# A change to a kernel

A Trainium2 kernel in raw Bass. Each change is traced through the code before it is run; then its result is given, and at the end why.

## The inputs

From the reference program:

~~~python
D_MODEL = 1024
BATCH = 1
SEQ = 256
DEPTH = 1
HEAD_DIM = 64
FOX_HEADS = 8
SWA_HEADS = 8
SWA_KV_HEADS = 2
SWA_GROUP = SWA_HEADS // SWA_KV_HEADS
WINDOW = 128
Q_BLOCK = 128
ROPE_THETA = 10000.0
N_GROUPS = 8
EXPERTS_PER_GROUP = 8
N_EXPERTS = N_GROUPS * EXPERTS_PER_GROUP
TOP_K = 2
D_EXPERT = D_MODEL // 2
MOE_BLOCK = 128
EPS = 1e-6
FOX_W = FOX_HEADS * HEAD_DIM
SWA_W = SWA_HEADS * HEAD_DIM
SWA_KV_W = SWA_KV_HEADS * HEAD_DIM
IN_SPLITS = (FOX_W, FOX_W, FOX_W, FOX_HEADS, SWA_W, SWA_KV_W, SWA_KV_W, D_MODEL, D_MODEL)
N_IN = sum(IN_SPLITS)
SPLIT_POINTS = tuple(int(v) for v in np.cumsum(IN_SPLITS)[:-1])
DEPTH_2 = 2
N_MIXERS = 2
N_MIX_HEADS = 12
W_MIX = N_MIX_HEADS * HEAD_DIM
N_MEM_HEADS = 4
W_MEM = N_MEM_HEADS * HEAD_DIM
N_MEM = 256
GMLP_CHUNK = 128
MOBA_BLOCK = 256
MOBA_TOPK = 3
MOBA_Q_BLOCK = 64
D_FF = int(math.ceil(8 * D_MODEL / 3 / 256) * 256)
ALPHA = (2.0 * DEPTH_2) ** 0.25
BETA = (8.0 * DEPTH_2) ** -0.25
LN_EPS = 1e-5
def setup_inputs(seed=0):
    out = dict(first_inputs(seed))
    for name, value in second_inputs(seed + 1).items():
        if name != "x":
            out[name + "_2"] = value
    return out
def setup_inputs(seed=0):
    import zlib
    import numpy as np
    out = dict(_drawn_inputs(seed))
    spreads = {}
    factors = {'b_gate': 4.441,
     'attn_sinks': 3.377,
     'b_group': 3.717,
     'b_expert': 4.104,
     'a_ln_v_g_2': 94.012,
     'a_ln_v_b_2': 94.418,
     'a_b_s_2': 9.187,
     'mem_2': 2.851,
     'w_mem_kv_2': 2.765}
    for name, (base, spread) in spreads.items():
        noise = np.random.default_rng([zlib.crc32(name.encode()), seed]).standard_normal(out[name].shape)
        drawn = base * np.exp(spread * noise) if base else spread * noise
        out[name] = __import__('jax').numpy.asarray(drawn.astype(out[name].dtype))
    for name, factor in factors.items():
        out[name] = (out[name] * factor).astype(out[name].dtype)
    return out
~~~

## The kernel

This version passes the check below. Parts that the changes do not touch are left out, as marked.

~~~python
import math
import numpy as np
import concourse.bass as bass
from concourse import mybir
F32 = mybir.dt.float32
F32R = mybir.dt.float32r
I32 = mybir.dt.int32
U32 = mybir.dt.uint32
ALU = mybir.AluOpType
ACT = mybir.ActivationFunctionType
X = mybir.AxisListType.X
P = 128
D = 1024
S = 256
KT = D // P
# ... lines 16 to 19 left out
ARENA = 49096
# ... lines 21 to 28 left out
SCALE = 0.125
# ... lines 30 to 36 left out
class Signal:
    def __init__(self, nc, name):
        self.sem = nc.alloc_semaphore(name)
        self.n = 0
        self.at = {}
    def up(self, *points, by=1):
        self.n += by
        for point in points:
            self.at[point] = self.n
        return self.sem, by
    def of(self, point):
        return self.sem, self.at[point] if Signal.counted else self.at.get(point, 0)
    def now(self):
        return self.sem, self.n
    counted = False
class Blank:
    def then_inc(self, *a):
        return self
# ... lines 55 to 57 left out
class Lane:
    def __init__(self, eng):
        self.eng = eng
        self.seen = {}
    def wait_ge(self, sem, value):
        if value > self.seen.get(sem.name, 0):
            self.seen[sem.name] = value
            if self.eng is not None:
                self.eng.wait_ge(sem, value)
    def dma_start(self, *a, **k):
        return BLANK if self.eng is None else self.eng.dma_start(*a, **k)
class TensorLane(Lane):
    def __init__(self, eng):
        super().__init__(eng)
        self.matmul, self.transpose = (blank, blank) if eng is None else (eng.matmul, eng.transpose)
# ... lines 73 to 76 left out
class ScalarLane(Lane):
    def __init__(self, eng):
        super().__init__(eng)
        self.copy, self.activation = (blank, blank) if eng is None else (eng.copy, eng.activation)
class VectorLane(Lane):
    def __init__(self, eng):
        super().__init__(eng)
        if eng is None:
            self.tensor_copy = self.tensor_tensor = self.tensor_scalar = self.scalar_tensor_tensor = blank
            self.tensor_reduce = self.reciprocal = self.max = self.max_index = self.bn_stats = self.bn_aggr = blank
        else:
            self.tensor_copy, self.tensor_tensor = eng.tensor_copy, eng.tensor_tensor
            self.tensor_scalar, self.scalar_tensor_tensor = eng.tensor_scalar, eng.scalar_tensor_tensor
            self.tensor_reduce, self.reciprocal = eng.tensor_reduce, eng.reciprocal
            self.max, self.max_index = eng.max, eng.max_index
            self.bn_stats, self.bn_aggr = eng.bn_stats, eng.bn_aggr
class PoolLane(Lane):
    def __init__(self, eng):
        super().__init__(eng)
        if eng is None:
            self.memset = self.affine_select = self.iota = self.tensor_tensor = blank
        else:
            self.memset, self.affine_select = eng.memset, eng.affine_select
            self.iota, self.tensor_tensor = eng.iota, eng.tensor_tensor
class Memory:
    def __init__(self, nc):
        self.nc = nc
        self.banks = [nc.alloc_psum_tensor(f"bank{i}", [P, 512], F32) for i in range(8)]
        self.small = nc.alloc_sbuf_tensor("small", [P, 768], F32)
        self.s_at, self.tinies, self.views = 0, {}, {}
    def sb(self, name, cols, dt=F32):
        return self.nc.alloc_sbuf_tensor(name, [P, cols], dt)
    def open_arena(self):
        self.base = (self.nc.sbuf_base + 31) // 32 * 32
# ... lines 111 to 121 left out
    def tiny(self, name, n=1):
        if name not in self.tinies:
            o = self.s_at
            self.s_at += n
            assert self.s_at <= 768
            self.tinies[name] = self.small[:, o:o + n]
        return self.tinies[name]
class Bank:
    def __init__(self, t, was):
        self.t, self.was = t, was
class Psum:
    def __init__(self, tensors):
        self.tensors, self.free = tensors, list(range(8))
        self.emptied = [None] * 8
        self.where = {}
    def take(self, key, signal, point, hold=False):
# ... lines 138 to 150 left out
    def of(self, key):
        return self.tensors[self.where[key]]
# ... lines 153 to 158 left out
def cols(w, at, n=S):
    return (lambda t: by_cols(t, n)), w[:, at:at + n].rearrange("(c p) n -> p c n", p=P), KT * n
# ... lines 161 to 164 left out
class Weights:
    def __init__(self, m, chunks, begin, loaded, s_hi, s_lo, s_used, split=0):
        self.raw_, self.hi_, self.lo_ = m.raw, m.hi, m.lo
        self.chunks, self.begin, self.loaded = chunks, begin, loaded
        self.s_hi, self.s_lo, self.s_used = s_hi, s_lo, s_used
        self.n_hi = self.n_lo = self.split = split
        self.at = 0
# ... lines 172 to 200 left out
class Stream:
    def __init__(self, m, chunks, loaded, s_hi, s_lo, s_used):
        self.raw, self.lo, self.hi = m.raw_b, m.lo_b, m.hi_b
        self.chunks, self.loaded = chunks, loaded
        self.s_hi, self.s_lo, self.s_used = s_hi, s_lo, s_used
        self.n_hi = self.n_lo = self.at = 0
# ... lines 207 to 224 left out
    def lower(self, dve, n):
        for i in range(self.n_lo, min(n, len(self.chunks))):
            dve.wait_ge(*self.s_hi.of(i))
            dve.tensor_tensor(self.lo[i % NRAW], self.raw[i % NRAW], self.hi[i % NH].bitcast(F32),
                              ALU.subtract).then_inc(*self.s_lo.up(i))
# ... lines 230 to 236 left out
class Job:
    def __init__(self, m, name, heads, qt, nkt, rows_of, score, value, mask, ready, put, sinks=None):
        self.name, self.heads, self.qt, self.nkt, self.width = name, heads, qt, nkt, P * nkt
        self.score, self.value, self.mask, self.ready, self.put, self.sinks = score, value, mask, ready, put, sinks
        self.nm, self.sm, self.rc = (m.tiny(f"{w}_{name}", heads) for w in ("nm", "sm", "rc"))
        per = 512 // self.width
        self.opened = {}
        self.units = [row[i:i + per] for i in range(0, heads // 2, per) for row in rows_of]
        self.groups = [(k * PER_BANK, min(PER_BANK, heads - k * PER_BANK)) for k in range(-(-heads // PER_BANK))]
class Put:
    def __init__(self, first, dst, after=()):
        self.first, self.dst, self.after = first, dst, after
# ... lines 249 to 256 left out
def memory_map(nc):
# ... lines 258 to 260 left out
    m.tri, m.tri_x = sb("tri", 2 * P), sb("tri_x", P)
# ... lines 262 to 264 left out
    m.kvmem, m.wsT = sb("kvmem", 4 * 512), sb("wsT", 12 * P)
# ... lines 266 to 274 left out
    late = ARENA - 648
# ... lines 276 to 283 left out
    m.hT = [region(f"hT{i}", KT * S, m.free if i == 0 else None, F32R) for i in range(2)]
# ... lines 285 to 293 left out
    m.gates = region("gates", 16 * S, after_pj)
    m.qsT, m.ksT = region("qsT", 4 * S), region("ksT", S)
    at = m.top
    m.pb_a = [region(f"p_a{i}", 512) for i in range(4)]
    m.ptb_a = [region(f"pt_a{i}", 512) for i in range(2)]
    m.osb_a = [region(f"o_a{i}", 512) for i in range(2)]
    m.cq = region("cq", S)
    m.rt = region("rt", 304)
# ... lines 302 to 305 left out
    m.rot, m.ck = m.wsT[:, 0:2 * 640], m.kvmem[:, :]
    m.ckv = m.ck.rearrange("p (h s) -> p h s", h=8)
# ... lines 308 to 341 left out
    mix = side + 6 * S + 2 * D
# ... lines 343 to 347 left out
    m.fT = [[region(f"f{i}{j}", 2 * S, mix if i + j == 0 else None, F32R) for j in range(2)] for i in range(3)]
    m.qb = region("qb", 6 * S, side)
    m.kb, m.vb = region("kb", 6 * S, mix), region("vb", 2 * WM)
    return m
class Signals:
    def __init__(self, nc):
        self.nc, self.by_name, self.round_end = nc, {}, None
        self.ring_a = [Signal(nc, f"s_a_ring{i}") for i in range(NR)]
        self.ring_m = [Signal(nc, f"s_m_ring{i}") for i in range(NS + 1)]
        self.ring_b = [Signal(nc, f"s_b_ring{i}") for i in range(NRAW)]
# ... lines 358 to 362 left out
        return [s for n, s in self.by_name.items() if n[0:2] in ("m_", "r_")] + self.ring_m
    def restart(self):
# ... lines 365 to 372 stand in the diff
        for job in jobs:
            for k in range(len(job.groups)):
                self.out_at[job.name, k] = n_out + len(self.out_at)
        self.end, self.n_out = base + len(self.units), n_out + len(self.out_at)
        (self.s_score, self.s_masked, self.s_peak, self.s_exps, self.s_p_turned, self.s_p_out, self.s_value,
         self.s_o_out, self.s_o_turned, self.s_o_hi, self.s_o_lo) = (s[n + tag] for n in (
             "score", "masked", "peak", "exps", "p_turned", "p_out", "value", "o_out", "o_turned", "o_hi", "o_lo"))
    def steps(self):
        return range(len(self.units) + 4)
    def last(self, u):
        job, hs = self.units[u]
        return hs is job.units[-1]
    def ripe(self, step):
# ... lines 386 to 392 stand in the diff
        if step % 2 == 0 and step < len(a.units):
            two = a.units[step:step + 2]
            bs = [ps.take(("score", a.base + step + i), *((a.s_exps if job.mask is None else a.s_masked), a.base + step + i))
# ... lines 396 to 401 left out
            for i in range(len(two[0][1])):
                parts = [job.score(hs[i], job.qt, w) for _, hs in two]
                for k in range(len(parts[0])):
                    for b, part in zip(bs, parts):
# ... lines 406 to 408 left out
            last.then_inc(*a.s_score.up(a.base + step))
        for go in fill.get(step, ()):
# ... lines 411 to 449 left out
def act_attend(act, ps, a, fill):
    for step in [*a.steps(), len(a.units) + 4]:
        if step % 2 == 0 and step < len(a.units):
            for u in range(step, min(step + 2, len(a.units))):
# ... lines 454 to 462 left out
                for i, h in enumerate(hs):
                    last = act.activation(p3[:, i, :], src[:, i, :], ACT.Exp, bias=job.nm[:, h:h + 1],
                                          scale=SCALE if job.mask is None else 1.0, accum_out=job.sm[:, h:h + 1])
# ... lines 466 to 469 left out
        for go in fill.get(step, ()):
# ... lines 471 to 478 left out
def dve_attend(dve, ps, a, fill):
    for step in [*a.steps(), len(a.units) + 4]:
# ... lines 481 to 510 left out
        for go in fill.get(step, ()):
# ... lines 512 to 520 left out
        for job, k in a.ripe(step):
# ... lines 522 to 528 left out
            dve.tensor_tensor(l3[at], ps.of(("o turned", n))[:, 0:nh * 64].rearrange("p (c s) -> p c s", s=P),
                              h3[at].bitcast(F32), ALU.subtract).then_inc(*a.s_o_lo.up(n, (job.name, k)))
        if 0 <= step - 3 < len(a.units) and a.last(step - 3):
# ... lines 532 to 541 left out
            for k, (h0, nh) in enumerate(job.groups):
# ... lines 543 to 545 left out
                dve.tensor_tensor(a.o[n % 2][:, 0:nh * 64].rearrange("p (h d) -> p h d", h=nh),
                                  ps.of(("o", n))[:, 0:nh * 64].rearrange("p (h d) -> p h d", h=nh),
                                  rc[:, h0:h0 + nh].unsqueeze(2).broadcast_to([P, nh, 64]), ALU.mult).then_inc(
                                      *a.s_o_out.up(n))
class Program:
    def __init__(self, nc, T, m, s):
        self.nc, self.T, self.m, self.s = nc, T, m, s
        live = Signal.counted
        self.pe = TensorLane(nc.tensor if live else None)
        self.act = ScalarLane(nc.scalar if live else None)
        self.dve = VectorLane(nc.vector if live else None)
        self.pool = PoolLane(nc.gpsimd if live else None)
        self.sp = Lane(nc.sync if live else None)
        self.lanes = (self.pe, self.act, self.dve, self.pool, self.sp)
        self.ps = Psum(m.banks)
        self.first_plan()
        self.round_plan()
        self.last_plan()
# ... lines 564 to 576 stand in the diff
        def fox_score(h, qt, width):
            r = rows64(h % 2)
            return [(qT3[r, h // 2, qt * P:(qt + 1) * P], kT3[r, h // 2, 0:width]),
                    (m.cq[r, qt * P:(qt + 1) * P], m.ckv[r, h, 0:width])]
# ... lines 581 to 583 left out
        jobs = [Job(m, f"fox{qt}", 8, qt, qt + 1, by_parity(8), fox_score,
                    lambda h, kt: self.vf3[:, kt, h * 64:h * 64 + 64], m.m_fox[:, P:] if qt == 0 else m.m_fox[:, :],
                    lambda: [(s["evicted"], "k1"), (s["forget"], "all")], Put(0, m.oT)) for qt in range(2)]
        jobs += [Job(m, f"swa{qt}", 8, qt, qt + 1, [[0, 1, 2, 3], [4, 5, 6, 7]], swa_score,
# ... lines 588 to 595 stand in the diff
        for t in range(2):
            sp.dma_start(m.x3[:, t, :], T["x"][0, t * P:(t + 1) * P, :]).then_inc(*s[f"x{t}"].up("in", by=16))
        for i in range(NR):
            self.w_a.load(sp, i)
        n = 0
        for w, k in ((T["b_gate"], 16), (T["ln_mix_g_2"], 16), (T["ln_mix_b_2"], 16), (T["ln_ffn_g_2"], 16),
# ... lines 602 to 604 left out
            sp.dma_start(m.vrow[n:n + k, :], flat.rearrange("(a p) -> a p", p=P)).then_inc(*s["vrow"].up("all", by=16))
# ... lines 606 to 608 left out
        sp.dma_start(self.bfb, T["b_forget"][0].partition_broadcast(P)).then_inc(*s["biases"].up("all", by=16))
        sp.dma_start(self.sinkb, T["attn_sinks"][0].partition_broadcast(P)).then_inc(*s["biases"].up("all", by=16))
        for dst, src in ((m.wr3[:, :, 0:8], T["w_group"][0].rearrange("(p c) n -> p c n", c=KT)),
# ... lines 612 to 615 left out
            sp.dma_start(dst, src).then_inc(*s["router"].up("all", by=16))
# ... lines 617 to 619 left out
        def free(i):
# ... lines 621 to 628 left out
            if i == 2:
                sp.wait_ge(*s["used"].of("gated"))
                sp.wait_ge(*s["mT_hi"].of("all"))
                sp.wait_ge(*s["mT"].of("all"))
        free(1)
        self.load_m(sp, 1)
        sp.wait_ge(*s["value"].of(self.attended))
# ... lines 636 to 638 left out
        sp.wait_ge(*s["o_turned"].of(self.mix.n_out - 1))
# ... lines 640 to 643 left out
    def pool_first(self):
        pool, m, s = self.pool, self.m, self.s
        own = s["pool_a"]
        def filled(name=None):
            return own.up(name or own.n)
        pool.memset(self.warm_in, 1.0).then_inc(*own.up("warm"))
        pool.memset(m.ident[:, :], 0.0).then_inc(*filled())
        pool.wait_ge(*own.now())
        pool.affine_select(out=m.ident[:, :], in_=m.ident[:, :], compare_op=ALU.not_equal, fill=1.0, base=0,
                           pattern=[[-1, P]], channel_multiplier=1).then_inc(*own.up("ident"))
        for w, value in ((m.ones, 1.0), (m.tri, 1.0), (m.tri_x, 1.0), (m.m_fox, 0.0), (m.m_swa, 0.0)):
            pool.wait_ge(*own.now())
            pool.memset(w[:, :], value).then_inc(*filled())
        pool.wait_ge(*own.now())
        pool.affine_select(out=m.tri[:, 0:P], in_=m.tri[:, 0:P], compare_op=ALU.is_ge, fill=0.0, base=0,
                           pattern=[[1, P]], channel_multiplier=-1).then_inc(*filled())
        pool.wait_ge(*own.now())
        pool.affine_select(out=m.tri_x[:, :], in_=m.tri_x[:, :], compare_op=ALU.is_gt, fill=0.0, base=0,
                           pattern=[[1, P]], channel_multiplier=-1).then_inc(*filled())
        pool.wait_ge(*own.now())
        pool.affine_select(out=m.m_fox[:, P:], in_=m.m_fox[:, P:], compare_op=ALU.is_ge, fill=NEG, base=0,
                           pattern=[[-1, P]], channel_multiplier=1).then_inc(*filled())
        pool.wait_ge(*own.now())
        pool.affine_select(out=m.m_swa[:, P:], in_=m.m_swa[:, P:], compare_op=ALU.is_ge, fill=NEG, base=0,
                           pattern=[[-1, P]], channel_multiplier=1).then_inc(*filled())
        pool.wait_ge(*own.now())
        pool.affine_select(out=m.m_swa[:, 0:P], in_=m.m_swa[:, 0:P], compare_op=ALU.is_gt, fill=NEG, base=0,
                           pattern=[[1, P]], channel_multiplier=-1).then_inc(*own.up("masks"))
        freq = (np.float32(10000.0) ** (-np.arange(32, dtype=np.float32) * np.float32(2.0) / np.float32(64.0)))
        for j in range(32):
            pool.wait_ge(*own.now())
            pool.memset(self.inv[:, j:j + 1], float(freq[j])).then_inc(*filled())
        for w, n, base in ((m.iota32, 32, -FAR), (m.iota64, 64, 0)):
# ... lines 677 to 698 stand in the diff
        sh, sl = pair(src)
        b = self.ps.take(name, evicted, name)
        pe.wait_ge(*b.was)
        for c in range(KT):
            pe.wait_ge(*ready[0].of((ready[1], c // 2)))
            for j in range(2):
                n = slice(j * P, (j + 1) * P)
                last = pe.mm3(b.t[:, j * S:(j + 1) * S], wh[:, c, n], wl[:, c, n], sh[:, c, :], sl[:, c, :],
                              c + j == 0, c + j == KT)
        last.then_inc(*w.s_used.up(i, name))
    def down(self, w, src, name, evicted, ready):
        pe = self.pe
        wh, wl, i = w.get(pe)
        sh, sl = pair(src)
        b = self.ps.take(name, evicted, name)
        pe.wait_ge(*b.was)
        for c in range(KT):
            pe.wait_ge(*ready[0].of((ready[1], c // 2)))
            for t in range(2):
                at = slice(t * P, (t + 1) * P)
                last = pe.mm3(b.t[:, t * S:(t + 1) * S], sh[:, c, at], sl[:, c, at], wh[:, c, :], wl[:, c, :],
                              c + t == 0, c + t == KT)
        last.then_inc(*w.s_used.up(i, name))
# ... lines 722 to 743 left out
    def pe_first(self):
        pe, ps, m, s, w = self.pe, self.ps, self.m, self.s, self.w_a
        b = ps.take("an", s["vec"], "attn")
        pe.wait_ge(*s["pool_a"].of("ident"))
        pe.wait_ge(*s["vrow_a"].of("in"))
        pe.transpose(b.t[:, 0:8], m.vrow_a[0:8, :], m.ident[0:8, 0:8]).then_inc(*s["vec_turned"].up("attn"))
        bs = [ps.take(("xn", c), s["hT"], ("w", c // 2)) for c in range(0, KT, 2)]
        for t in range(2):
            pe.wait_ge(*s["xn"].of(t))
            for c in range(0, KT, 2):
# ... lines 754 to 757 left out
                if t == 1:
                    last.then_inc(*s["xn_turned"].up(c))
        hT = (s["hT"], "lo")
        for n in ("q0", "q1"):
            self.across(w, m.hT, n, s["evicted"], hT)
        b = ps.take("vec", s["vec"], "all")
        pe.wait_ge(*b.was)
        pe.wait_ge(*s["vrow"].of("all"))
# ... lines 766 to 773 stand in the diff
            b = ps.take(("pf", t), s["evicted"], ("pf", t))
            pe.wait_ge(*b.was)
            for c in range(KT):
# ... lines 777 to 798 stand in the diff
                b = ps.take(("rot", t), s["rot_out"], t)
                pe.wait_ge(*b.was)
                pe.wait_ge(*s["rotated"].of(t))
# ... lines 802 to 810 left out
        def onward(k, i):
            wh, wl, chunk = w.get(pe, by_four)
            pe.wait_ge(*s["o_lo"].of(("swa1" if k else "fox1", 0)))
            for j in range(0, 4, 2):
                b = ps.take(("on", k, i, j), s["gated"], ("read", k, i, j))
                pe.wait_ge(*b.was)
                for h in range(2):
                    n = slice((j + h) * P, (j + h + 1) * P)
                    for c in range(4):
                        last = pe.mm3(b.t[:, h * S:(h + 1) * S], wh[:, c, n], wl[:, c, n], oh3[:, 4 * k + c, :],
                                      ol3[:, 4 * k + c, :], c == 0, c == 3)
# ... lines 822 to 829 stand in the diff
        def turn_x(t):
            pe.wait_ge(*s["x_attended"].of(("x1", 2 * t + 1)))
# ... lines 832 to 859 left out
        for t in range(2):
            pe.wait_ge(*s["mem"].of("all"))
# ... lines 862 to 881 left out
        pe.matmul(b.t[:, 0:64], m.ones[:, :], A3[:, 1, :], start=False, stop=True).then_inc(*s["count"].up("all"))
# ... lines 883 to 888 left out
        pe, ps, m = self.pe, self.ps, self.m
# ... lines 890 to 899 left out
        pe, ps, m, s = self.pe, self.ps, self.m, self.s
# ... lines 901 to 907 left out
    def act_warm(self, func, s=None):
        self.act.wait_ge(*self.s["pool_a"].of("warm"))
        return self.act.activation(self.warm_out, self.warm_in, func)
    def act_first(self):
        act, ps, m, s, w = self.act, self.ps, self.m, self.s, self.w_a
# ... lines 913 to 923 left out
        for c in range(0, KT, 2):
            n = c // 2 % 2
            act.wait_ge(*s["hT"].of(("w", c // 2)))
            act.copy(m.hT[0][:, c * S:(c + 2) * S], m.gates[:, n * 2 * S:(n + 1) * 2 * S]).then_inc(*s["hT_hi"].up(c // 2))
        def evict(name, dst, src):
            act.wait_ge(*s["used"].of(name))
            act.copy(dst, src).then_inc(*s["evicted"].up(name))
        at = [0]
        def split(n=NB):
            w.upper(act, at[0] + n)
            at[0] += 1
        for i in range(2):
            split()
            evict(f"q{i}", m.qT[:, 2 * i * S:(2 * i + 2) * S], ps.of(f"q{i}")[:, :])
# ... lines 938 to 961 stand in the diff
                act.wait_ge(*s["vec"].of("all"))
                act.wait_ge(*s["used"].of(("gate", i)))
                for h in range(2):
                    n = 2 * i + h
                    last = act.activation(m.gates[:, n * S:(n + 1) * S], ps.of(("gate", i))[:, h * S:(h + 1) * S],
# ... lines 967 to 980 stand in the diff
                act.copy(m.qsT.rearrange("p (g s) -> p g s", g=4)[:, :, t * P:(t + 1) * P],
                         ps.of(("rot", t))[:, :].rearrange("p (g s) -> p g s", g=4)).then_inc(*s["rot_out"].up(t))
            act.wait_ge(*s["rot_turned"].of("k"))
            act.copy(m.ksT, ps.of(("rot", "k"))[:, 0:S]).then_inc(*s["rot_out"].up("k"))
        def sigmoids():
            act.wait_ge(*s["evicted"].now())
# ... lines 987 to 994 stand in the diff
            for j in (0, 2):
                at_ = slice((4 * i + j) * S, (4 * i + j + 2) * S)
                act.wait_ge(*s["gated"].of(("sum", i, j)))
                act.copy(m.mT[0][:, at_], m.gates[:, 8 * S:][:, at_]).then_inc(*s["mT_hi"].up((i, j), "all"))
# ... lines 999 to 1001 left out
        for t in range(2):
            act.wait_ge(*s["x_attended"].of(("x1", 2 * t + 1)))
            act.activation(m.junk, m.x3[:, t, :], ACT.Square, accum_out=m.tiny(f"ss_h{t}")).then_inc(
                *s["rms_act"].up(("sum", "h", t)))
            self.copy_x(act.copy, t, t)
            r1 = m.tiny(f"r1_h{t}")
# ... lines 1008 to 1010 left out
        for t in range(2):
            act.wait_ge(*s["rms_dve"].of(("scale", "h", t)))
            act.activation(xr4[:, t].rearrange("p k n -> p n k"), m.x3[:, t, :].rearrange("p (n k) -> p n k", k=8),
                           ACT.Identity, scale=m.tiny(f"r2_h{t}")).then_inc(*s["xr"].up(t))
# ... lines 1015 to 1029 left out
    def dve_split(self, dst, gain, off, tmp, turned, s_hi, s_w, name, midway=None):
        dve, m = self.dve, self.m
        late = None
        def rest():
            g, l, w, h = late
            dve.wait_ge(*s_hi.of(g if name is None else (name, g)))
            dve.tensor_tensor(l, w, h.bitcast(F32), ALU.subtract).then_inc(
                *s_w.up(("lo", g) if name is None else (name, g)))
        for c in range(0, KT, 2):
# ... lines 1039 to 1049 left out
            late = (g, l, w, h)
# ... lines 1051 to 1053 left out
    def dve_first(self):
        dve, ps, m, s, w = self.dve, self.ps, self.m, self.s, self.w_a
# ... lines 1056 to 1060 left out
        def turned(c):
            dve.wait_ge(*s["xn_turned"].of(c))
            if c == 0:
                dve.wait_ge(*s["vec"].now())
            if c >= 4:
                dve.wait_ge(*s["hT"].of(("lo", c // 2 - 2)))
            return ps.of(("xn", c))
        self.dve_split(m.hT, 88, None, m.gates, turned, s["hT_hi"], s["hT"], None, lambda: w.lower(dve, 1))
        at = [0]
        def split(n=NB):
            w.lower(dve, at[0] + n)
            at[0] += 1
        split()
# ... lines 1074 to 1082 stand in the diff
                          self.bfb.unsqueeze(1).broadcast_to([P, 2, 8]), ALU.add).then_inc(*s["lf"].up("z"))
        dve.wait_ge(*s["lf"].now())
        dve.scalar_tensor_tensor(az, z, -1.0, z, ALU.mult, ALU.max).then_inc(*s["lf"].up("abs"))
# ... lines 1086 to 1092 stand in the diff
        dve.tensor_copy(self.posf, m.pos_i[:, :]).then_inc(*rope.up("pos"))
        dve.wait_ge(*s["pool_a"].of("iota"))
        dve.wait_ge(*rope.now())
        for t in range(2):
            last = dve.tensor_scalar(ang[:, t * 32:(t + 1) * 32], self.inv, self.posf[:, t:t + 1], None, ALU.mult)
# ... lines 1098 to 1113 left out
        dve.tensor_scalar(rn, ang, math.pi, -2 * math.pi, ALU.is_gt, ALU.mult).then_inc(*rope.up("over"))
        dve.wait_ge(*rope.now())
        dve.tensor_tensor(ang, ang, rn, ALU.add).then_inc(*rope.up("under"))
# ... lines 1117 to 1134 stand in the diff
            if t == 1:
                dve.wait_ge(*s["rotated"].of(0))
            dve.tensor_tensor(tmp[0], hv[:, :, 0:32], cs, ALU.mult)
            dve.tensor_tensor(tmp[1], hv[:, :, 32:64], si, ALU.mult)
            dve.tensor_tensor(tmp[2], hv[:, :, 32:64], cs, ALU.mult)
            dve.tensor_tensor(tmp[3], hv[:, :, 0:32], si, ALU.mult).then_inc(*rope.up(("products", t)))
            dve.wait_ge(*rope.now())
            for at_, i, j, op in ((0, 0, 1, ALU.subtract), (32, 2, 3, ALU.add)):
                qo = rot3[:, t, 0:512].rearrange("p (g k d) -> p k g d", g=4, k=2)[:, :, :, at_:at_ + 32]
                ko = rot3[:, t, 512:640].rearrange("p (k d) -> p k d", k=2)[:, :, at_:at_ + 32]
                for k in range(2):
# ... lines 1146 to 1153 stand in the diff
            for j in (0, 2):
                at_ = slice((4 * i + j) * S, (4 * i + j + 2) * S)
                dve.wait_ge(*s["used"].of(("on", 0, i, j)))
                dve.tensor_tensor(m.gates[:, at_], m.gates[:, at_], ps.of(("on", 0, i, j))[:, :], ALU.mult).then_inc(
# ... lines 1158 to 1165 stand in the diff
            split()
            for j in (0, 2):
                at_ = slice((4 * i + j) * S, (4 * i + j + 2) * S)
                gs = m.gates[:, 8 * S:][:, at_]
# ... lines 1170 to 1174 left out
                dve.tensor_tensor(gs, gs, m.gates[:, at_], ALU.add).then_inc(*s["gated"].up(("sum", i, j)))
                h, l = (z_[:, at_] for z_ in m.mT)
                dve.wait_ge(*s["mT_hi"].of((i, j)))
                dve.tensor_tensor(l, gs, h.bitcast(F32), ALU.subtract).then_inc(*s["mT"].up(2 * i + j // 2, "all"))
        for i in range(4):
            split(NB if i < 3 else NB - 1)
        dve.wait_ge(*s["router"].of("all"))
        dve.tensor_tensor(m.wr3, m.wr3, self.g8.unsqueeze(2).broadcast_to([P, KT, 72]), ALU.mult).then_inc(
# ... lines 1183 to 1206 left out
    def dve_mean(self, tag, t):
        dve, m, s = self.dve, self.m, self.s
        dve.wait_ge(*s["rms_act"].of(("sum", tag, t)))
        dve.tensor_scalar(m.tiny(f"r1_{tag}{t}"), m.tiny(f"ss_{tag}{t}"), 1.0 / D, EPS, ALU.mult, ALU.add).then_inc(
            *s["rms_dve"].up(("mean", tag, t)))
    def dve_scale(self, tag, t):
# ... lines 1213 to 1215 left out
        dve.reciprocal(r2, m.tiny(f"r1_{tag}{t}")).then_inc(*s["rms_dve"].up(("scale", tag, t)))
# ... lines 1217 to 1240 left out
    def round_plan(self):
# ... lines 1242 to 1246 left out
        chunks = []
# ... lines 1248 to 1265 left out
        self.own = [m.zb, m.yy]
# ... lines 1267 to 1294 left out
        dve, ps, m, s, v = self.dve, self.ps, self.m, self.s, self.route
# ... lines 1296 to 1360 left out
        dve.tensor_copy(m.rounds[:, :], rfl).then_inc(*done.up("all"))
# ... lines 1362 to 1397 left out
        dve, ps, m = self.dve, self.ps, self.m
# ... lines 1399 to 1412 left out
    def pe_round(self):
        pe, ps, m, s = self.pe, self.ps, self.m, self.s
# ... lines 1415 to 1445 left out
        def first(hb, xe):
# ... lines 1447 to 1529 left out
        act, ps, m, s = self.act, self.ps, self.m, self.s
# ... lines 1531 to 1555 left out
        act, ps, m, s = self.act, self.ps, self.m, self.s
# ... lines 1557 to 1562 left out
        dve, ps, m, s = self.dve, self.ps, self.m, self.s
# ... lines 1564 to 1601 left out
        nc, pe, act, dve, ps, m, s, v = self.nc, self.pe, self.act, self.dve, self.ps, self.m, self.s, self.route
# ... lines 1603 to 1626 left out
        self.ps = Psum(m.banks)
# ... lines 1628 to 1636 left out
    def last_plan(self):
# ... lines 1638 to 1640 left out
        chunks = []
        for layer, (wi, order) in enumerate(((T["a_w_in_2"][0], (3, 4, 5, 6, 0, 1, 2)),
# ... lines 1643 to 1646 left out
            down = [rows(w_fout[layer], 2 * i) for i in range(self.n_f)]
# ... lines 1648 to 1664 left out
        def moba_jobs(i):
# ... lines 1666 to 1668 left out
            def value(h, kt):
# ... lines 1670 to 1673 left out
        buf = (m.pb_b, m.ptb_b, m.osb_b)
        self.mem0 = Attention(s, "_b", buf, mem_jobs(0), 0, 0)
        jobs = mem_jobs(1) + [j for i in range(3) for j in moba_jobs(i)]
        self.moba = Attention(s, "_b", buf, jobs, self.mem0.end, self.mem0.n_out)
    def sp_last(self):
# ... lines 1679 to 1698 left out
        for i in range(NRAW, len(w.chunks)):
            w.load(sp, i)
            if i in gains:
                n, gain, bias = gains[i]
# ... lines 1703 to 1714 left out
    def pe_last(self):
        pe, ps, m, s, w = self.pe, self.ps, self.m, self.s, self.w_b
# ... lines 1717 to 1753 left out
        def across(name, evicted, n):
            wh, wl, i = w.get(pe)
            b = ps.take(name, evicted, name)
            pe.wait_ge(*b.was)
            pe.wait_ge(*s["xT"].of((n, 1, 1)))
            for c in range(KT):
                for j in range(2):
                    k, at = slice(j * P, (j + 1) * P), slice(j * S, (j + 1) * S)
                    last = pe.mm3(b.t[:, at], wh[:, c, k], wl[:, c, k], xh[:, c, :], xl[:, c, :], c + j == 0, c + j == KT)
            last.then_inc(*s["used_b"].up(i, name))
# ... lines 1764 to 1788 left out
        def tail(n, banks, name, parts):
            got = []
            def first():
# ... lines 1792 to 1861 left out
        fill = {0: [lambda: across(("uT", 1), ev, 0)], 2: [lambda: across(("uT", 2), ev, 0)], 3: [spatial]}
# ... lines 1863 to 1874 left out
        fill = {4 * i + 2 * k: [lambda i=i, name=name: across((name, 1, i), ev, 2)]
                for i in range(3) for k, name in enumerate("qk")}
        first, rest = tail(3, banks1, ("mix", 1), [(cat, c0, outs) for c0 in (0, 2, 4)])
# ... lines 1878 to 1881 left out
    def act_last(self):
        act, ps, m, s, w = self.act, self.ps, self.m, self.s, self.w_b
        at = [0]
        def split(n=NH):
            w.upper(act, at[0] + n)
            at[0] += 1
# ... lines 1888 to 1893 left out
        def evict(name, dst, tiles=False):
            src = ps.of(name)[:, :]
            act.wait_ge(*s["used_b"].of(name))
            act.copy(dst, src.rearrange("p (t n) -> p t n", t=2) if tiles else src).then_inc(*s["evicted_b"].up(name))
# ... lines 1898 to 2002 left out
        fill = {4 * i + 2 * k: [lambda i=i, name=name: heads(name, i)] for i in range(3) for k, name in enumerate("qk")}
# ... lines 2004 to 2009 left out
    def dve_last(self):
        dve, ps, m, s, w = self.dve, self.ps, self.m, self.s, self.w_b
        at = [0]
        def split(n=NH):
            w.lower(dve, at[0] + n)
            at[0] += 1
# ... lines 2016 to 2085 left out
        own = s["rms_last"]
# ... lines 2087 to 2120 left out
        own = s["gmlp"]
# ... lines 2122 to 2150 left out
        for i in range(0, 12, 4):
# ... lines 2152 to 2154 left out
            bias = m.bsb[:, i // 2 * P:(i // 2 + 2) * P].rearrange("p (c s) -> p c s", c=2)
# ... lines 2156 to 2172 left out
        fill = {2 * k: [split] for k in range(6)}
# ... lines 2174 to 2234 left out
def kernel(**inputs):
# ... lines 2236 to 2241 left out
    for name in _INS:
        w = _np.ascontiguousarray(inputs[name])
        arrays[f"in_{name}_dram"] = w
        tensors[name] = nc.dram_tensor(f"in_{name}_dram", w.shape, _mybir.dt.from_np(w.dtype), kind="ExternalInput").ap()
    tensors["out"] = nc.dram_tensor("out_dram", (1, S, D), F32, kind="ExternalOutput").ap()
# ... lines 2247 to 2249 left out
~~~

## The check

Each version is built for the chip and then run in the instruction-level simulator with its race detector on. The run must end, and the outputs must be finite and agree with the reference within bounds. A version can fail by a data race, a semaphore race, a deadlock, NaN or inf, wrong values, a read of memory that it has not written, or a refusal by the build. The simulator fills memory that was never written with NaN and refuses most reads of bytes that still belong to an earlier tile.

## Change 1, to the kernel above

~~~diff
--- before.py
+++ after.py
@@ -365,8 +365,8 @@
         for s in [*self.by_name.values(), *self.ring_a, *self.ring_m, *self.ring_b]:
             s.n = 0
 class Attention:
-    def __init__(self, s, tag, buf, jobs, base, n_out, hold=0):
-        self.jobs, self.base, self.hold = jobs, base, hold
+    def __init__(self, s, tag, buf, jobs, base, n_out, hold=0, late=0):
+        self.jobs, self.base, self.hold, self.late = jobs, base, hold, late
         self.p, self.pt, self.o = buf
         self.units = [(job, hs) for job in jobs for hs in job.units]
         self.out_at = {}
@@ -386,7 +386,7 @@
         return [(self.units[u][0], k) for u in range(len(self.units)) if self.last(u) and self.turn_step(u) == step
                 for k in range(len(self.units[u][0].groups))]
     def turn_step(self, u):
-        first = max(u + 3 + 2, self.hold)
+        first = max(u + 3 + 2 + self.late, self.hold)
         return min(first, len(self.units) + 4)
 def pe_attend(pe, ps, a, ident, fill):
     for step in [*a.steps(), len(a.units) + 4]:
@@ -564,13 +564,17 @@
     def first_plan(self):
         m, s, T = self.m, self.s, self.T
         w_in = T["w_in"][0]
-        chunks = [cols(w_in, S * i) for i in range(6)] + [cols(w_in, 1536, 264), cols(w_in, 1800), cols(w_in, 2056)]
+        chunks = [cols(w_in, S * i) for i in range(4)] + [cols(w_in, 1536, 264)]
+        chunks += [cols(w_in, S * i) for i in (4, 5)] + [cols(w_in, 1800), cols(w_in, 2056)]
         chunks += [cols(w_in, 2312 + S * i) for i in range(8)]
         chunks += [short(T[n][0], c) for n in ("w_proj_fox", "w_proj_swa") for c in (0, 512)]
         chunks += [rows(T["w_out"][0], c) for c in (0, 2, 4, 6)]
         self.w_a = Weights(m, chunks, -len(chunks) % NR, s.ring_a, s["hi"], s["lo"], s["used"])
-        self.g8, self.bfb, self.sinkb, self.inv, self.d8 = (
-            m.tiny(n, k) for n, k in (("g8", 8), ("bfb", 8), ("sinkb", 8), ("inv", 32), ("d8", 8)))
+        self.g8, self.bfb, self.sinkb, self.inv = (
+            m.tiny(n, k) for n, k in (("g8", 8), ("bfb", 8), ("sinkb", 8), ("inv", 32)))
+        self.cq_scale, self.cq_bias, self.ck_scale, self.ck_bias = (
+            m.tiny(n, k) for n, k in (("cq_scale", 1), ("cq_bias", 1), ("ck_scale", 8), ("ck_bias", 8)))
+        self.lf = m.wsT[:, 2 * 640:].rearrange("p (t r x) -> p t r x", t=2, r=4)
         self.warm_in, self.warm_out, self.posf = m.tiny("warm_in"), m.tiny("warm_out"), m.tiny("posf", 2)
         self.pj3, self.vf3 = (w.rearrange("p (t n) -> p t n", t=2) for w in (m.pj, m.vf))
         qT3, kT3, qs3 = (w.rearrange("p (c s) -> p c s", s=S) for w in (m.qT, m.kT, m.qsT))
@@ -588,8 +592,9 @@
                      lambda h, kt: self.pj3[:, kt, 648 + 64 * (h // 4):712 + 64 * (h // 4)],
                      m.m_swa[:, P:] if qt == 0 else m.m_swa[:, :], lambda: [(s["rot_out"], "k")], Put(4, m.oT),
                      sinks=self.sinkb) for qt in range(2)]
-        self.mix = Attention(s, "", (m.pb_a, m.ptb_a, m.osb_a), jobs, 0, 0, hold=7)
+        self.mix = Attention(s, "", (m.pb_a, m.ptb_a, m.osb_a), jobs, 0, 0, hold=11, late=1)
         self.mix.s_sink = s["sink"]
+        self.fillers = (0, 1, 2, 3, 4, 6, 7, 8, 9, 10)
         self.attended = self.mix.end - 1
     def sp_first(self):
         sp, m, s, T = self.sp, self.m, self.s, self.T
@@ -677,22 +682,20 @@
             pool.wait_ge(*own.now())
             pool.iota(w[:, :], pattern=[[1, n]], base=base, channel_multiplier=0,
                       allow_small_or_imprecise_dtypes=True).then_inc(*own.up("iota"))
-        for w in (self.d8, m.ck):
+        for w in (self.cq_scale, self.cq_bias, self.ck_scale, self.ck_bias):
             pool.wait_ge(*own.now())
             pool.memset(w, 0.0).then_inc(*filled())
-        pool.wait_ge(*own.now())
-        pool.wait_ge(*s["xn_turned"].of(KT - 2))
-        pool.memset(m.cq, 0.0).then_inc(*filled())
         for r in (0, 64):
             pool.wait_ge(*own.now())
-            pool.memset(m.cq[r + 32:r + 40, :], 1.0).then_inc(*filled())
+            pool.memset(self.cq_scale[r:r + 8, :], 8.0).then_inc(*filled())
             pool.wait_ge(*own.now())
-            pool.affine_select(out=m.ckv[r:r + 8], in_=m.ckv[r:r + 8], compare_op=ALU.not_equal, fill=1.0, base=0,
-                               pattern=[[-1, 8], [0, S]], channel_multiplier=1).then_inc(*filled())
-            pool.wait_ge(*own.now())
-            pool.affine_select(out=self.d8[r + 32:r + 40, :], in_=self.d8[r + 32:r + 40, :],
-                               compare_op=ALU.not_equal, fill=1.0, base=0, pattern=[[-1, 8]],
-                               channel_multiplier=1).then_inc(*own.up("ck"))
+            pool.memset(self.cq_bias[r + 32:r + 40, :], 1.0).then_inc(*filled())
+            for w, r0, value in ((self.ck_bias, r, 1.0), (self.ck_scale, r + 32, -8.0)):
+                pool.wait_ge(*own.now())
+                pool.affine_select(out=w[r0:r0 + 8, :], in_=w[r0:r0 + 8, :], compare_op=ALU.not_equal, fill=value,
+                                   base=0, pattern=[[-1, 8]], channel_multiplier=1).then_inc(*own.up("ck"))
+        pool.wait_ge(*own.now())
+        pool.memset(m.wsT[:, 2 * 640:], 0.0).then_inc(*own.up("lf"))
     def across(self, w, src, name, evicted, ready):
         pe = self.pe
         wh, wl, i = w.get(pe)
@@ -766,8 +769,6 @@
         pe.transpose(b.t[:, 0:88], m.vrow[0:88, :], m.ident[0:88, 0:88]).then_inc(*s["vec_turned"].up("all"))
         for n in ("k0", "k1"):
             self.across(w, m.hT, n, s["evicted"], hT)
-        for n in ("v0", "v1"):
-            self.down(w, m.hT, n, s["evicted"], hT)
         wh, wl, i = w.get(pe)
         sh, sl = pair(m.hT)
         for t in range(2):
@@ -777,22 +778,20 @@
                 at = slice(t * P, (t + 1) * P)
                 last = pe.mm3(b.t[:, 0:264], sh[:, c, at], sl[:, c, at], wh[:, c, :], wl[:, c, :], c == 0, c == KT - 1)
             last.then_inc(*(s["used"].up(("pf", 0)) if t == 0 else s["used"].up(i, ("pf", 1))))
-        for n in ("p0", "p1"):
-            self.down(w, m.hT, n, s["evicted"], hT)
-        def gate(i):
-            return lambda: self.across(w, m.hT, ("gate", i), s["evicted"], hT)
-        gate(0)()
+        self.down(w, m.hT, "v0", s["evicted"], hT)
         b = ps.take("forget", s["forget"], "all")
         pe.wait_ge(*b.was)
         pe.wait_ge(*s["lf"].of("lf"))
         pe.wait_ge(*s["pool_a"].of("masks"))
-        lf = m.rt[:, 288:304]
-        for r in (0, 32, 64, 96):
-            pe.matmul(b.t[r:r + 8, 0:S], lf[:, 0:8], m.tri[:, :], start=True, stop=False)
-            last = pe.matmul(b.t[r:r + 8, P:S], lf[:, 8:16], m.tri[:, 0:P], start=False, stop=True)
-        last.then_inc(*s["forget_sum"].up("all"))
-        gate(1)()
-        gate(2)()
+        lf = m.wsT[:, 2 * 640:]
+        pe.matmul(b.t[:, 0:S], lf[:, 0:P], m.tri[:, :], start=True, stop=False)
+        pe.matmul(b.t[:, P:S], lf[:, P:2 * P], m.tri[:, 0:P], start=False, stop=True).then_inc(
+            *s["forget_sum"].up("all"))
+        self.down(w, m.hT, "v1", s["evicted"], hT)
+        def proj(i):
+            return lambda: self.down(w, m.hT, f"p{i}", s["evicted"], hT)
+        def gate(i):
+            return lambda: self.across(w, m.hT, ("gate", i), s["evicted"], hT)
         rot3 = m.rot.rearrange("p (t n) -> p t n", t=2)
         def turn_rotated():
             for t in range(2):
@@ -822,8 +821,8 @@
                 last.then_inc(*(s["used"].up(("on", k, i, 0)) if j == 0 else
                                 s["used"].up(chunk, ("on", k, i, 2), "gated")))
         pe.wait_ge(*s["evicted"].of("v1"))
-        fill = {step: [gate(i)] for step, i in zip((0, 1, 2, 4, 6), range(3, 8))}
-        fill.update({3: [turn_rotated], 13: [lambda: onward(0, 0)], 15: [lambda: onward(0, 1)]})
+        fill = {step: [go] for step, go in zip(self.fillers, [proj(0), proj(1)] + [gate(i) for i in range(8)])}
+        fill.update({5: [turn_rotated], 13: [lambda: onward(0, 0)], 15: [lambda: onward(0, 1)]})
         pe_attend(pe, ps, self.mix, m.ident, fill)
         for i in range(2):
             onward(1, i)
@@ -938,24 +937,36 @@
         for i in range(2):
             split()
             evict(f"k{i}", m.kT[:, 2 * i * S:(2 * i + 2) * S], ps.of(f"k{i}")[:, :])
-        for i in range(2):
-            split()
-            evict(f"v{i}", self.vf3[:, :, i * S:(i + 1) * S], ps.of(f"v{i}")[:, :].rearrange("p (t n) -> p t n", t=2))
         split()
         for t in range(2):
             evict(("pf", t), self.pj3[:, t, 0:264], ps.of(("pf", t))[:, 0:264])
-        for i in range(2):
-            split()
-            evict(f"p{i}", self.pj3[:, :, 264 + S * i:264 + S * (i + 1)],
-                  ps.of(f"p{i}")[:, :].rearrange("p (t n) -> p t n", t=2))
         az = m.rt[:, 272:288]
         act.wait_ge(*s["lf"].of("abs"))
         act.activation(az, az, ACT.Exp, scale=-1.0).then_inc(*s["rope_act"].up("exp"))
         act.wait_ge(*s["lf"].of("plus"))
         act.activation(az, az, ACT.Ln).then_inc(*s["rope_act"].up("ln"))
+        def values(i):
+            split()
+            evict(f"v{i}", self.vf3[:, :, i * S:(i + 1) * S], ps.of(f"v{i}")[:, :].rearrange("p (t n) -> p t n", t=2))
+        values(0)
+        act.wait_ge(*s["forget_sum"].of("all"))
+        act.wait_ge(*s["pool_a"].of("ck"))
+        sums = ps.of("forget")[:, 0:S]
+        act.activation(m.cq, sums, ACT.Identity, scale=self.cq_scale, bias=self.cq_bias)
+        for h in range(8):
+            last = act.activation(m.ckv[:, h, :], sums, ACT.Identity, scale=self.ck_scale[:, h:h + 1],
+                                  bias=self.ck_bias[:, h:h + 1])
+        last.then_inc(*s["forget"].up("all"))
+        values(1)
         sn = m.rt[:, 128:256]
         act.wait_ge(*s["rope_dve"].of("angles"))
         act.activation(sn, sn, ACT.Sin).then_inc(*s["rope_act"].up("sin"))
+        def proj(i):
+            def go():
+                split()
+                evict(f"p{i}", self.pj3[:, :, 264 + S * i:264 + S * (i + 1)],
+                      ps.of(f"p{i}")[:, :].rearrange("p (t n) -> p t n", t=2))
+            return go
         def gate(i):
             def go():
                 split()
@@ -967,14 +978,6 @@
                                           ACT.Identity, bias=m.vec[:, n:n + 1])
                 last.then_inc(*s["evicted"].up(("gate", i)))
             return go
-        gate(0)()
-        act.wait_ge(*s["forget_sum"].of("all"))
-        act.wait_ge(*s["pool_a"].of("ck"))
-        for r in (0, 64):
-            act.activation(m.cq[r:r + 8, :], ps.of("forget")[r:r + 8, 0:S], ACT.Copy, scale=8.0).then_inc(
-                *s["rope_act"].up(("cq", r)))
-        gate(1)()
-        gate(2)()
         def rotated():
             for t in range(2):
                 act.wait_ge(*s["rot_turned"].of(t))
@@ -987,8 +990,8 @@
             for i in range(2):
                 at_ = slice(i * 8 * S, (i + 1) * 8 * S)
                 act.activation(m.gates[:, at_], m.gates[:, at_], ACT.Sigmoid).then_inc(*s["sigmoid"].up(i))
-        fill = {step: [gate(i)] for step, i in zip((0, 1, 2, 4, 6), range(3, 8))}
-        fill.update({3: [rotated], 9: [sigmoids], 13: [split], 15: [split]})
+        fill = {step: [go] for step, go in zip(self.fillers, [proj(0), proj(1)] + [gate(i) for i in range(8)])}
+        fill.update({5: [rotated], 11: [sigmoids], 13: [split], 15: [split]})
         act_attend(act, ps, self.mix, fill)
         for i in range(2):
             split()
@@ -1074,9 +1077,9 @@
         split()
         dve.wait_ge(*s["vec_turned"].of("all"))
         dve.tensor_copy(m.vec[:, 0:88], ps.of("vec")[:, 0:88]).then_inc(*s["vec"].up("all"))
-        for i in range(7):
+        for i in range(3):
             split()
-        az, lf, z = m.rt[:, 272:288], m.rt[:, 288:304], m.rt[:, 256:272]
+        az, z = m.rt[:, 272:288], m.rt[:, 256:272]
         dve.wait_ge(*s["evicted"].of(("pf", 1)))
         dve.wait_ge(*s["biases"].of("all"))
         dve.tensor_tensor(z.rearrange("p (t h) -> p t h", t=2), self.pj3[:, :, 0:8],
@@ -1086,7 +1089,12 @@
         dve.wait_ge(*s["rope_act"].of("exp"))
         dve.tensor_scalar(az, az, 1.0, None, ALU.add).then_inc(*s["lf"].up("plus"))
         dve.wait_ge(*s["rope_act"].of("ln"))
-        dve.scalar_tensor_tensor(lf, z, 0.0, az, ALU.min, ALU.subtract).then_inc(*s["lf"].up("lf"))
+        dve.wait_ge(*s["pool_a"].of("lf"))
+        for r in range(4):
+            last = dve.scalar_tensor_tensor(self.lf[:, :, r, 0:8], z.rearrange("p (t h) -> p t h", t=2), 0.0,
+                                            az.rearrange("p (t h) -> p t h", t=2), ALU.min, ALU.subtract)
+        last.then_inc(*s["lf"].up("lf"))
+        split()
         ang, rn, sn = m.rt[:, 0:64], m.rt[:, 64:128], m.rt[:, 128:256]
         rope = s["rope_dve"]
         dve.wait_ge(*s["pos"].of("in"))
@@ -1117,18 +1125,11 @@
         dve.wait_ge(*rope.now())
         dve.tensor_scalar(sn[:, 64:128], ang, pi, -pi, ALU.min, ALU.max).then_inc(*rope.up("angles"))
         split()
-        dve.wait_ge(*s["forget_sum"].of("all"))
-        for r in (0, 64):
-            dve.wait_ge(*s["rope_act"].of(("cq", r)))
-            dve.scalar_tensor_tensor(m.ckv[r + 32:r + 40],
-                                     ps.of("forget")[r + 32:r + 40, 0:S].unsqueeze(1).broadcast_to([8, 8, S]), -8.0,
-                                     self.d8[r + 32:r + 40, :].unsqueeze(2).broadcast_to([8, 8, S]), ALU.mult,
-                                     ALU.mult).then_inc(*s["forget"].up("all"))
         rot3 = m.rot.rearrange("p (t n) -> p t n", t=2)
-        tmp = [w_[:, 0:320].rearrange("p (h d) -> p h d", h=10) for w_ in (m.osb_a[0], *m.pb_a[0:3])]
-        dve.wait_ge(*s["rope_act"].of("sin"))
-        dve.wait_ge(*s["evicted"].of("p1"))
-        for t in range(2):
+        tmp = [m.gates[:, 11 * S + 320 * i:11 * S + 320 * (i + 1)].rearrange("p (h d) -> p h d", h=10) for i in range(4)]
+        def rotate(t):
+            dve.wait_ge(*s["rope_act"].of("sin"))
+            dve.wait_ge(*s["evicted"].of("p1"))
             hv = self.pj3[:, t, 8:648].rearrange("p (h d) -> p h d", h=10)
             cs = sn[:, 64 + 32 * t:96 + 32 * t].unsqueeze(1).broadcast_to([P, 10, 32])
             si = sn[:, 32 * t:32 * t + 32].unsqueeze(1).broadcast_to([P, 10, 32])
@@ -1146,8 +1147,6 @@
                     dve.tensor_tensor(qo[:, k], tmp[i][:, 4 * k:4 * k + 4], tmp[j][:, 4 * k:4 * k + 4], op)
                 last = dve.tensor_tensor(ko, tmp[i][:, 8:10], tmp[j][:, 8:10], op)
             last.then_inc(*s["rotated"].up(t))
-        split()
-        split()
         def fox_part(i):
             split()
             dve.wait_ge(*s["sigmoid"].of(1))
@@ -1158,8 +1157,9 @@
                     *s["gated"].up(("read", 0, i, j)))
         dve.wait_ge(*s["biases"].of("all"))
         dve.wait_ge(*s["pool_a"].of("masks"))
-        dve.wait_ge(*s["rotated"].of(1))
-        fill = {step: [split] for step in (0, 1, 2, 4, 6)}
+        fill = {step: [split] for step in self.fillers}
+        for t in range(2):
+            fill[2 + t].append(lambda t=t: rotate(t))
         fill.update({13: [lambda: fox_part(0)], 15: [lambda: fox_part(1)]})
         dve_attend(dve, ps, self.mix, fill)
         for i in range(2):
~~~

### Trace

1. Hunks in order.
- `Attention` gains `late`; `turn_step` becomes `max(u + 3 + 2 + self.late, self.hold)`.
- `first_plan`: the `pf` chunk (1536, 264) moves from index 6 to 4. `d8` (8) is dropped; `cq_scale`, `cq_bias`, `ck_scale`, `ck_bias` (18) are added. `self.lf` is a view of `wsT[:, 1280:]`. `hold=11, late=1`; ten `fillers`.
- Pool: the memsets of `ck`, `cq` and the `xn_turned` wait go; the small tables and the `lf` memset come.
- PE: order is k, pf, v0, forget, v1; `proj` and all gates become fill; rotation turns at step 5.
- ACT: `values`, then cq/ck from the forget bank; `proj` and gates in fill; sigmoids at 11.
- DVE: 3 splits instead of 7, four lf writes, the ckv ops removed, tmp moved to `m.gates[:, 11*S...]`, `rotate` at steps 2 and 3.

2. Chunk order against consumers. The list is q0, q1, k0, k1 (0-3), pf 4, v0 5, v1 6, p0 7, p1 8, gates 9-16, on 17-20, out 21-24: 25 chunks. PE calls `w.get` as q0, q1, k0, k1, pf, v0, v1, then fillers p0, p1, gate0-7, then `onward`. The orders are equal.

3. Split counts on DVE. Before: 2 + 7 + 1 + 2 + 5 + 2 + 2 + 4 = 25. After: 2 + 3 + 1 + 1 + 10 + 2 + 2 + 4 = 25. The third of the last four calls covers chunks below 23 + NB and the last below 24 + NB - 1; reaching chunk 24 takes NB of at least 2. On ACT: before 2+2+2+1+2+8+2+2+4 = 25, after 2+2+1+1+1+10+2+2+4 = 25.

4. Could moving pf ahead strand a chunk? Before the wait on `evicted ("pf", 1)`, DVE has made five splits, covering chunks below 4 + NB, at least 6. Chunk 4 is ready, and so is v0's chunk 5. The sixth split sits after lf; lf needs ACT's exp and ln, which now follow the pf evictions and precede `values(0)`. ACT's fifth split precedes those evictions. PE's v1 (6) is covered by the fifth split. No cycle here.

5. At step 0 of attention DVE's split has at = 7 and PE uses chunk 7; before, it was 12 against 12. ACT's is 7 against 7; before, 12 against 12. At step 10: DVE at = 16, PE chunk 16 + 1 = 17 comes at step 13, and gate7 is chunk 16 at step 10. The relation never gets tighter than before.

6. The forget sum. `wsT` has 12 * 128 = 1536 columns; 1280 onward is 256 = 2 * 4 * 32. `lf[:, 0:P]` is tile 0 with head h at columns 32r + h. The output is [128, 256], partition 32r + h holding head h. `m.tri` is [128, 256], triangle then ones; the second matmul adds tile 1 into columns P:S. This equals the removed four-group form. K = M = 128 and 256 fp32 columns stay in one bank.

7. Are all 256 lf columns written before PE reads? Pool memsets them, `up("lf")`; DVE waits `pool_a.of("lf")`, writes columns 0:8 of each 32 with shape [P, 2, 8] on all three operands, and the last increments `lf`. PE waits `lf`. `rot` ends at 1280, so the two do not overlap.

8. cq and ck values. cq rows 0-7 and 64-71: 8 * sum + 0; rows 32-39 and 96-103: 0 * sum + 1; others 0. ck rows r..r+7: scale 0, bias 1 on the diagonal; rows r+32..r+39: scale -8 on the diagonal, bias 0. `affine_select` is called on slices starting at 0, 32, 64, 96 with the same pattern `d8` had. The dot product gives 8F_q - 8F_k as before. All sums are finite because the unused lf columns are zero.

9. Operands of the new activations: PSUM fp32 source, [P,1] pointers for scale and bias, SBUF output. The Trainium skill's ScalarE page ("ScalarE: Activation LUTs") states out = func(scale*in + bias) with [128,1] pointer operands. Pool cannot touch PSUM, and it does not here. ACT waits `forget_sum` and `pool_a.of("ck")`; every Pool write of the four tables is chained by `own.now()`, and "ck" records the last select. The nine results share one increment on the last activation of one FIFO engine.

10. The removed `xn_turned` wait stood before Pool's write of `cq`. The first writer of `cq` is now ACT after `forget_sum`, which PE raises after its xn transposes. The job's ready list still waits `forget` "all", whose only remaining increment comes after the cq write.

11. Tiny space: growth of 10 of 768 columns; the total cannot be formed from printed lines.

12. tmp in gates: 2816 + 4 * 320 = 4096 = 16 * 256, an exact fit. Gate i writes columns 2i*S to (2i+2)*S. Gate5 covers 2560-3072 and is the first to overlap. Does ACT write gate5 before `rotate` is done? Gate5 is at step 8. ACT's step 5 `rotated` waits `rot_turned` of t, which PE raises after waiting `rotated` of t, t = 0 and 1. So the last tmp read precedes it. Gates 0-4 end at 2560, below 2816.
The early hT work in `gates` precedes on DVE itself, and ACT's reads of it (columns 0-1024) do not overlap.

13. `rotate(0)` at DVE step 2 waits `evicted.of("p1")`, ACT step 1, from PE step 1 using chunk 8, lowered by DVE before attention. It also waits `sin`, before ACT's attention. In each fill list `split` comes before `rotate`. Each comprehension entry is its own list and keys 2 and 3 exist. PE turns at 5, before swa scores at step 6. The swa values in `pj3` are evicted by ACT before `rot_out` "k", which the job waits for.
The dropped wait on `rotated(1)` guarded tmp inside `pb_a`/`osb_a`; tmp no longer lies there.

14. Turn steps. Units: fox0 0-1, fox1 2-5, swa0 6-7, swa1 8-11; 12 in all, steps 0-16. Before: 7, 10, 12, 16. After: fox0 max(7, 11) = 11, fox1 max(11, 11) = 11, swa0 13, swa1 min(17, 16) = 16. Gate7 reads hT at step 10, so any reuse of hT by `oT` from step 11 stays behind it.

15. Output buffers: `a.o[n % 2]`, two. Assuming one group per job, swa0 (n = 2) writes `a.o[0]` at DVE step 10, while fox0's turn is at PE step 11. Does that lock? DVE would stand at the end of step 10, after its mask, fill and ripe work. PE step 11 has no score and no fill; it needs fox0 and fox1 outputs (DVE steps 4 and 8) and probabilities of earlier units. The bank of ("o", 2), which only that blocked multiply empties, was just released. If banks are handed out in rotation it is last in line, and step 11 takes about four. The guard and PE's body lie in left-out lines; from the printed ones no cycle appears. swa1 (n = 3) writes at 14, after turn 11.

16. Sigmoids at ACT step 11 follow gate7 at 10, and `fox_part` at 13 waits `sigmoid` 1. `onward(0)` at 13 waits `o_lo` fox1 from step 11.

17. Weighing: no fault is shown. The weakest spots are the step 10 / 11 buffer reuse on `a.o[0]` and the tiny total. The riskiest new access is tmp in `gates` against gate5, closed by ACT's `act.wait_ge(*s["rot_turned"].of(t))`. The version is expected to pass.

Verdict before the run: it passes the check (chance of passing: 79 in 100).

### Result

The version passed the check. It also gave the right result on a Trainium2 chip.

## Why change 1 passed

A near version failed with a data race:

~~~text
RaceCondition: Single-core race (core 0)
WRITE(oT1_74) without proper synchronization with prior op READ(hT1_72) which is PE instruction #795, but this WRITE is only synchronized with PE instructions through #786.
Prior Instruction I-1022 :  PE Matmult wait:S[s_evicted]>=14 out=[dt.float32@bank1_set:[[512, 128], [1, 256]]] in=[dt.float32r@hT1_72_set:[[2048, 128], [1, 256]], dt.float32r@hi2_57_set:[[2112, 128], [1, 128]]] start_tensor_calc=True stop_tensor_calc=False tile_size=(128, 128) tile_position=(0, 0) 
[cut]
~~~

From that version to this one:

~~~diff
--- before.py
+++ after.py
@@ -593,5 +593,5 @@
                      m.m_swa[:, P:] if qt == 0 else m.m_swa[:, :], lambda: [(s["rot_out"], "k")], Put(4, m.oT),
                      sinks=self.sinkb) for qt in range(2)]
-        self.mix = Attention(s, "", (m.pb_a, m.ptb_a, m.osb_a), jobs, 0, 0, hold=7, late=1)
+        self.mix = Attention(s, "", (m.pb_a, m.ptb_a, m.osb_a), jobs, 0, 0, hold=11, late=1)
         self.mix.s_sink = s["sink"]
         self.fillers = (0, 1, 2, 3, 4, 6, 7, 8, 9, 10)
~~~

The easiest thing to break is the reuse of the `hT` bytes by `oT`. The fillers now put gate5, gate6 and gate7 at steps 8, 9 and 10, and each reads `m.hT`. Fox0's last unit is u = 1, so `max(u + 3 + 2 + self.late, self.hold)` gives 7 under the near version's `hold=7`, and 11 under `hold=11`.

With 7, the `oT` splits wait only for transposes that PE issues at step 7, ahead of those three gates. The message shows this: the write of `oT1_74` is synchronized with PE only through #786, while #795 still reads `hT1_72` with 256 moving columns. The reader is likely gate5; the message does not name it.

With 11, the transposes follow gate7 in PE program order. The TensorE page says matmuls complete in program order, so the `o_turned` signal covers every gate read. Before the change, the last gate stood at step 6, and `hold=7` protected the same bytes. The deciding rule, that a write must be synchronized with another engine's last read of aliased bytes, comes from the message; the step numbers come from the code.

The trace in hindsight. The forecast was right. Step 14 decided it: turns at 11, 11, 13 and 16, with gate7 at step 10 ahead of any `oT` write. Step 17 ranked `tmp` in `gates` as the riskiest access instead, though step 12 closes that soundly.

In step 5, the call at step 10 runs with at = 16 (7 plus nine earlier fillers); 17 is the value for the call at step 13.

Step 15 rested on left-out lines and on guesses about groups and bank order. The pass settles that no deadlock arises there. It also settles the tiny total of step 11, since the assert on 768 held.

To carry over. When fill work that reads a buffer moves to later steps of a pipeline, recompute the first step at which an aliasing buffer is written, and check that the signal its writer waits for comes after the last reader in the reading engine's order.
